# A change to a kernel

A Trainium2 kernel in Tile. Each change is traced through the code before it is run; then its result is given, and at the end why.

## The inputs

From the reference program:

~~~python
D_MODEL = 1024
BATCH = 1
SEQ = 1024
DEPTH = 1
N_MIXERS = 2
N_A_LAYERS = (DEPTH + N_MIXERS - 1) // N_MIXERS
N_B_LAYERS = DEPTH // N_MIXERS
A_HEADS = D_MODEL // 128
A_HEAD_DIM = 128
A_V_DIM = 128
Q_RANK = 256
KV_RANK = 256
IDX_HEADS = 8
IDX_DIM = 64
TOPK_MAX = 256
Q_BLOCK = 128
A_IN = Q_RANK + KV_RANK + IDX_DIM + IDX_HEADS
NUM_BUCKETS = 32
MAX_DISTANCE = 128
G_HEADS = 4
G_KD = D_MODEL // 2
G_VD = D_MODEL
G_DK = G_KD // G_HEADS
G_DV = G_VD // G_HEADS
G_RANK = 16
GATE_TAU = 16.0
CHUNK = 64
B_IN = 2 * G_KD + 2 * G_VD + G_RANK
D_FF = 2816
CONV_WIDTH = 3
EPS = 1e-6
kernel_name = "hybrid_dsa_gla_convffn"
_drawn_inputs = setup_inputs
def setup_inputs(seed: int = 0) -> dict:
    key = jax.random.key(seed)
    ks = iter(jax.random.split(key, 40))
    f32 = jnp.float32
    def w(shape, fan_in):
        return jax.random.normal(next(ks), shape, f32) * fan_in ** -0.5
    def gain(shape):
        return 1.0 + 0.05 * jax.random.normal(next(ks), shape, f32)
    def small(shape, s=0.02):
        return s * jax.random.normal(next(ks), shape, f32)
    nA, nB = N_A_LAYERS, N_B_LAYERS
    return {
        "x": jax.random.normal(next(ks), (BATCH, SEQ, D_MODEL), f32),
        "c": jax.random.normal(next(ks), (BATCH, D_MODEL), f32),
        "rel_bias": small((NUM_BUCKETS, A_HEADS), 0.2),
        "a_w_in": w((nA, D_MODEL, A_IN), D_MODEL),
        "a_g_cq": gain((nA, Q_RANK)),
        "a_g_ckv": gain((nA, KV_RANK)),
        "a_w_uq": w((nA, Q_RANK, A_HEADS * A_HEAD_DIM), Q_RANK),
        "a_w_uk": w((nA, A_HEADS, A_HEAD_DIM, KV_RANK), A_HEAD_DIM),
        "a_w_uv": w((nA, A_HEADS, KV_RANK, A_V_DIM), KV_RANK),
        "a_w_qi": w((nA, Q_RANK, IDX_HEADS * IDX_DIM), Q_RANK),
        "a_w_o": w((nA, A_HEADS * A_V_DIM, D_MODEL), A_HEADS * A_V_DIM),
        "b_w_in": w((nB, D_MODEL, B_IN), D_MODEL),
        "b_w_g2": w((nB, G_RANK, G_KD), G_RANK),
        "b_b_g": small((nB, G_KD)),
        "b_g_norm": gain((nB, G_VD)),
        "b_w_o": w((nB, G_VD, D_MODEL), G_VD),
        "ada_w": w((DEPTH, D_MODEL, 6 * D_MODEL), D_MODEL),
        "ada_b": small((DEPTH, 6 * D_MODEL)),
        "g_mix": gain((DEPTH, D_MODEL)),
        "g_ffn": gain((DEPTH, D_MODEL)),
        "f_w_in": w((DEPTH, D_MODEL, 2 * D_FF), D_MODEL),
        "f_conv_w": w((DEPTH, CONV_WIDTH, D_FF), CONV_WIDTH),
        "f_conv_b": small((DEPTH, D_FF)),
        "f_w_out": w((DEPTH, D_FF, D_MODEL), D_FF),
        "g_final": gain((D_MODEL,)),
    }
def setup_inputs(seed=0):
    import zlib
    import numpy as np
    out = dict(_drawn_inputs(seed))
    spreads = {}
    factors = {'rel_bias': 4.442, 'a_g_cq': 4.461, 'a_g_ckv': 3.092, 'g_mix': 3.35, 'f_conv_b': 6.658}
    for name, (base, spread) in spreads.items():
        noise = np.random.default_rng([zlib.crc32(name.encode()), seed]).standard_normal(out[name].shape)
        drawn = base * np.exp(spread * noise) if base else spread * noise
        out[name] = __import__('jax').numpy.asarray(drawn.astype(out[name].dtype))
    for name, factor in factors.items():
        out[name] = (out[name] * factor).astype(out[name].dtype)
    return out
~~~

## The kernel

This version passes the check below. Parts that the changes do not touch are left out, as marked.

~~~python
import heapq
import math
from contextlib import ExitStack
import numpy as np
import concourse.bass as bass
import concourse.tile as tile
from concourse import mybir
F = mybir.dt.float32
R = mybir.dt.float32r
U = mybir.dt.uint32
BF = mybir.dt.bfloat16
AF = mybir.ActivationFunctionType
OP = mybir.AluOpType
T, D, P = 1024, 1024, 128
NT, KD = T // P, D // P
H, HD, RANK = 8, 128, 256
IH, ID = 8, 64
A_IN = 584
NSEL = 256
DFF = 2816
NF = DFF // P
EPS = 1e-6
MASKED = -1.0e30
NEAR = 2 * P
NSLOT = 35
PASSES = 5
FILL_A = 4
FILL_1 = (3, 8, 13, 18, 23, 28)
FILL_2 = (0, 2, 4, 6, 8, 10)
SPLIT = 6
STEPS_D = (0, 2, 4, 6, 8, 10, 12, 14, 16, 18)
STEEP = 2.0 ** 26
TOPK_STEPS = 26
ADA_AT, ADA_STEP = 10, 0.9
ON_ACT = (5, 7)
WO_AT = (24, 32, 38, 41, 44, 46, 48, 49)
I32 = mybir.dt.int32
LATER = (1.5, 3.0, 1.5)
LEAD = 2
D_LAG = 3
APART = 5
END_DVE = {(1, 0), (1, 1), (3, 0), (3, 1), (5, 0), (5, 1), (7, 1)}
END_LATER = (0.6, 1.9, 0.9, 1.4)
LOAD_AT = (3, 3)
FO_AT = (2, 4, 7)
def body(ctx, tc, a):
    nc = tc.nc
    pe, act, dve, pool = nc.tensor, nc.scalar, nc.vector, nc.gpsimd
    const = ctx.enter_context(tc.tile_pool(name="const", bufs=1))
    big_pool = ctx.enter_context(tc.tile_pool(name="big", bufs=2))
    slots = ctx.enter_context(tc.tile_pool(name="slots", bufs=NSLOT))
    dram = ctx.enter_context(tc.tile_pool(name="dram", bufs=1, space=bass.MemoryType.DRAM))
    ctx.enter_context(tc.manual_schedule())
    psum_ctx = ctx.enter_context(ExitStack())
    psum = psum_ctx.enter_context(tc.tile_pool(name="psum", bufs=4, space=bass.MemoryType.PSUM))
    def big(shape, dt, name):
        return big_pool.tile(shape, dt, name=name, tag="big")
    def slot(shape, dt, name):
        return slots.tile(shape, dt, name=name, tag="slot")
    def bank2(name):
        return psum.tile([P, 1024], F, name=name, tag="ps")
    def col(n, name, dt=F):
        return const.tile([P, n], dt, name=name)
    def cyc(n, name, bufs, dt=F):
        return const.tile([P, n], dt, name=name, tag=name, bufs=bufs)
    def split(dst_h, dst_l, src, low):
        act.copy(dst_h, src)
        low.tensor_tensor(dst_l, src, dst_h.bitcast(F), op=OP.subtract)
    def three(out, lh, ll, rh, rl, first, last):
        pe.matmul(out, lh, rh, start=first, stop=False)
        pe.matmul(out, lh, rl, start=False, stop=False)
        pe.matmul(out, ll, rh, start=False, stop=last)
    def pipelined(units, order):
        depth = max(lag for _, lag in order)
        for r in range(len(units) + depth):
            for s, lag in order:
                if 0 <= r - lag < len(units):
                    units[r - lag][s]()
    small = const.tile([P, 8 + 48 + 16 + 4 + 22 * 4 + 6 + 8], F, name="small")
    nc.sync.dma_start(small, a["small"])
    c_t = small[:, 0:8]
    adab = small[:, 8:56]
    gmix = small[:, 56:64]
    gffn = small[:, 64:72]
    gcq = small[:, 72:74]
    gckv = small[:, 74:76]
    convw = small[:, 76:142]
    convb = small[:, 142:164]
    zval = small[:, 164:170]
    iota8 = small[:, 170:178]
    ident = const.tile([P, P], F, name="ident")
    nc.sync.dma_start(ident, a["ident"])
    misc, misc_end = slot([P, 1024], F, "misc"), [0]
    def mis(n, dt=F):
        o = misc_end[0]
        misc_end[0] = o + n
        v = misc[:, o:o + n]
        return v if dt == F else v.bitcast(dt)
    tri = mis(P)
    ones = const.tile([P, P], F, name="ones")
# ... lines 101 to 105 left out
    def ada_load(m, k):
        w = slot([P, 1024], F, f"ada{m}_{k}")
        nc.sync.dma_start(w, a["ada_w"][k * P:(k + 1) * P, m * D:(m + 1) * D])
        return w
    def ada_step(acc, w, k):
        if k == 0:
            dve.tensor_scalar(acc, w, cond[:, 0:1], None, op0=OP.mult)
        else:
            dve.scalar_tensor_tensor(acc, w, cond[:, k:k + 1], acc, op0=OP.mult, op1=OP.add)
    def ada_cols(acc, m, name):
        ps = bank2("adac")
        for k in range(KD):
            pe.matmul(ps[:, k:k + 1], acc[:, k * P:(k + 1) * P], ones[:, 0:1], start=True, stop=True)
        out = col(8, name)
        dve.tensor_tensor(out, ps[:, 0:8], adab[:, m * 8:(m + 1) * 8], op=OP.add)
        return out
    def ada_row(acc, m, name):
        row = slot([P, 1024], F, name)
        nc.sync.dma_start(row, bass.AP(tensor=a["ada_b"].tensor, offset=a["ada_b"].offset + m * D,
                                       ap=[[0, P], [1, D]]))
        ps = bank2("adar")
        for j in range(2):
            pe.matmul(ps[:, j * 512:(j + 1) * 512], ones, acc[:, j * 512:(j + 1) * 512], start=True, stop=True)
        dve.tensor_tensor(row, ps, row, op=OP.add)
        return row
    def ada_all(m):
        acc = slot([P, 1024], F, f"acc{m}")
        for k in range(KD):
            ada_step(acc, ada_load(m, k), k)
        return acc
    ada = {}
    def ada_piece(m, k):
        if k == 0:
            ada[m] = slot([P, 1024], F, f"acc{m}")
        ada_step(ada[m], ada_load(m, k), k)
    def rstd(ss, n, width, name):
        t = cyc(width, name, 4)
        dve.tensor_scalar(t, ss, 1.0 / n, EPS, op0=OP.mult, op1=OP.add)
        r = cyc(width, name + "r", 4)
        pool.tensor_tensor(r, t, mhalf.to_broadcast([P, width]), op=OP.pow)
        return r
    def bc(cols):
        return cols[:, :, None].to_broadcast([P, cols.shape[-1], P])
    def norm(src):
        ss = cyc(1, "ss", 4)
        xn = slot([P, 1024], F, "xn")
        act.activation(xn, src, AF.Square, accum_out=ss)
        rs = rstd(ss, D, 1, "rx")
        dve.tensor_scalar(xn, src, rs, None, op0=OP.mult)
        return xn
    def modulate_t(xn, amul, shift, out_h, out_l, low):
        ps = bank2("xt")
        for k in range(KD):
            pe.transpose(ps[:, k * P:(k + 1) * P], xn[:, k * P:(k + 1) * P], ident)
        t = slot([P, KD, P], F, "ht")
        dve.tensor_tensor(t, ps.rearrange("p (k t) -> p k t", k=KD), bc(amul), op=OP.mult)
        dve.tensor_tensor(t, t, bc(shift), op=OP.add)
        split(out_h, out_l, t, low)
    x_in, xns, hts = {}, {}, {}
    def load_x(t):
        x_in[t] = slot([P, 1024], F, f"x{t}")
        nc.sync.dma_start(x_in[t], a["x"][t * P:(t + 1) * P, :])
    def to_ht(t):
        ps = bank2("xt")
        for k in range(KD):
            pe.transpose(ps[:, k * P:(k + 1) * P], xns[t][:, k * P:(k + 1) * P], ident)
        hts[t] = slot([P, KD, P], R, "h_h"), slot([P, KD, P], R, "h_l")
        split(*hts[t], ps.rearrange("p (k t) -> p k t", k=KD), dve)
# ... lines 174 to 194 left out
    for k in range(KD):
        act.activation(win_h[:, k], win[k], AF.Copy, scale=a_m[:, k:k + 1])
        dve.scalar_tensor_tensor(win_l[:, k], win[k], a_m[:, k:k + 1], win_h[:, k].bitcast(F),
                                 op0=OP.mult, op1=OP.subtract)
    acc_sh = slot([P, 1024], F, "acc0")
    sh_row = slot([P, A_IN], F, "shrow")
    def shift_row():
        sh_m = ada_cols(acc_sh, 0, "sh_m")
        part = slot([P, A_IN], F, "part")
        for k in range(KD):
            if k == 0:
                dve.tensor_scalar(part, win[k], sh_m[:, 0:1], None, op0=OP.mult)
            else:
                dve.scalar_tensor_tensor(part, win[k], sh_m[:, k:k + 1], part, op0=OP.mult, op1=OP.add)
        return part
    def shift_row2(part):
        ps = bank2("shr")
        pe.matmul(ps[:, 0:256], ones, part[:, 0:256], start=True, stop=True)
        pe.matmul(ps[:, 512:840], ones, part[:, 256:584], start=True, stop=True)
        act.copy(sh_row[:, 0:256], ps[:, 0:256])
        act.copy(sh_row[:, 256:584], ps[:, 512:840])
    cq_h, cq_l, ck_h, ck_l = {}, {}, {}, {}
    ki_h = slot([P, 1024], R, "kih")
# ... lines 218 to 222 left out
    def a_mm(t):
        h_h, h_l = hts[t]
        ps_a[t] = ps = bank2("win")
        for o0, c0, n in ((0, 0, 256), (512, 256, 328)):
            for k in range(KD):
                three(ps[:, o0:o0 + n], h_h[:, k], h_l[:, k], win_h[:, k, c0:c0 + n], win_l[:, k, c0:c0 + n],
                      k == 0, k == KD - 1)
    raws = {}
    def a_raw(t):
        ps = ps_a[t]
        raws[t] = raw = slot([P, A_IN], F, "raw")
        if t < 4:
            act.copy(raw[:, 0:256], ps[:, 0:256])
            act.copy(raw[:, 256:584], ps[:, 512:840])
        else:
            dve.tensor_tensor(raw[:, 0:256], ps[:, 0:256], sh_row[:, 0:256], op=OP.add)
            dve.tensor_tensor(raw[:, 256:584], ps[:, 512:840], sh_row[:, 256:584], op=OP.add)
    def a_norm(t):
        raw = raws[t]
        ss = cyc(2, "ss2", 4)
        cn_a[t] = cn = slot([P, 640], F, "cn")
        if t < 4:
            dve.tensor_tensor(raw, raw, sh_row, op=OP.add)
        act.activation(cn[:, 0:256], raw[:, 0:256], AF.Square, accum_out=ss[:, 0:1])
        act.activation(cn[:, 256:512], raw[:, 256:512], AF.Square, accum_out=ss[:, 1:2])
        rs = rstd(ss, RANK, 2, "rc")
        act.copy(cn[:, 512:640].rearrange("p (r j) -> p r j", r=2),
                 raw[:, None, 512:576].to_broadcast([P, 2, ID]))
        dve.tensor_scalar(cn[:, 0:256], raw[:, 0:256], rs[:, 0:1], None, op0=OP.mult)
        dve.tensor_scalar(cn[:, 256:512], raw[:, 256:512], rs[:, 1:2], None, op0=OP.mult)
        wi = cyc(IH, "wi", 2)
        dve.tensor_scalar(wi, raw[:, 576:584], c_w, None, op0=OP.mult)
        dve.scalar_tensor_tensor(w_abs[:, t], wi, -1.0, wi, op0=OP.mult, op1=OP.max)
        dve.tensor_scalar(w_sgn[:, t], wi, 0.0, 2.0, op0=OP.is_ge, op1=OP.mult)
        dve.tensor_scalar(w_sgn[:, t], w_sgn[:, t], -1.0, None, op0=OP.add)
    def a_ct(t):
# ... lines 259 to 264 left out
        for j in range(5):
            pe.transpose(pt[:, j * P:(j + 1) * P], cn[:, j * P:(j + 1) * P], ident)
        cs = slot([P, 4, P], F, "cs")
        for j, g in ((0, gcq), (2, gckv)):
# ... lines 269 to 273 left out
        ts = slice(t * P, (t + 1) * P)
        act.copy(ki_h[:, ts], pt[:, 512:640])
        dve.tensor_tensor(ki_l[:, ts], pt[:, 512:640], ki_h[:, ts].bitcast(F), op=OP.subtract)
    def load_w2(src, c0, name):
        w = slot([P, 2, 512], F, name)
        nc.sync.dma_start(w, src.rearrange("(k p) n -> p k n", p=P)[:, :, c0:c0 + 512])
        wh = slot([P, 2, 512], R, name + "h")
        wl = slot([P, 2, 512], R, name + "l")
        split(wh, wl, w, pool)
        return wh, wl
    w_now = {}
    def prep(key):
        name, g = key
        w_now[key] = load_w2(a[name], g * 512, f"{name}{g}")
    wq = []
    def early():
        wq.extend(load_w2(a["a_w_qi"], 0, "wqi"))
        prep(("w_uv", 0))
        prep(("w_uv", 1))
# ... lines 293 to 295 left out
    def a_in(t):
        if t < NT:
            xns[t] = norm(x_in[t])
# ... lines 299 to 341 left out
    a_raw(6)
    kt = big([P, H, T], F, "kt")
    vv = big([P, NT, H * HD], F, "vv")
    wq_h, wq_l = wq
    def unit_kq(name, g, h, dst, ch, cl, scale):
        wh, wl = w_now[name, g]
        ps = bank2("kp")
        for hf in range(2):
            for k in range(2):
                three(ps[:, hf * 512:(hf + 1) * 512], wh[:, k, h * P:(h + 1) * P], wl[:, k, h * P:(h + 1) * P],
                      ch[hf][:, k], cl[hf][:, k], k == 0, k == 1)
        if scale:
            act.activation(dst, ps, AF.Copy, scale=scale)
        else:
            act.copy(dst, ps)
    def unit_v(g, t):
        wh, wl = w_now["w_uv", g]
        ps = bank2("vp")
        for j in range(2):
            hf, o = divmod(t + j, 4)
            for k in range(2):
                sl = slice(o * P, (o + 1) * P)
                three(ps[:, j * 512:(j + 1) * 512], ck_h[hf][:, k, sl], ck_l[hf][:, k, sl],
                      wh[:, k], wl[:, k], k == 0, k == 1)
        act.copy(vv[:, t:t + 2, g * 512:(g + 1) * 512], ps.rearrange("p (j n) -> p j n", j=2))
    qt = {}
    fill = []
    for t0 in (0, 4):
# ... lines 370 to 372 left out
    for g in range(2):
        for h in range(4):
            fill.append((("w_ukt", g), lambda g=g, h=h: unit_kq("w_ukt", g, h, kt[:, 4 * g + h], ck_h, ck_l, None)))
    for g in range(2):
        for h in range(4):
            fill.append((("w_uq", g), lambda g=g, h=h: unit_kq("w_uq", g, h, qt[4 * g + h], cq_h, cq_l, HD ** -0.5)))
    keys = [("w_uv", 0), ("w_uv", 1), ("w_ukt", 0), ("w_ukt", 1), ("w_uq", 0), ("w_uq", 1)]
    def run_fill():
        key, f = fill.pop(0)
        f()
        i = keys.index(key)
        if all(k != key for k, _ in fill) and i + 3 < len(keys):
            prep(keys[i + 3])
    qi = [slot([P, 1024], R, f"qi{h}") for h in range(IH)]
    def q_idx(hf):
        t0 = 256 if hf == 0 else 0
        for j in range(4):
            ps = bank2("qi")
# ... lines 391 to 395 left out
            v = slice(hf * 512 + t0, hf * 512 + 512)
            act.copy(ta[0:64, v], o[0:64])
            act.copy(tb[64:128, v], o[64:128])
            dve.tensor_tensor(ta[64:128, v], o[0:64], ta[0:64, v].bitcast(F), op=OP.subtract)
            dve.tensor_tensor(tb[0:64, v], o[64:128], tb[64:128, v].bitcast(F), op=OP.subtract)
# ... lines 401 to 404 left out
    ps = bank2("rb")
    pe.matmul(ps[0:H, 0:384], relb, oneh, start=True, stop=True)
    line = slot([H, 384], F, "line")
    act.copy(line, ps[0:H, 0:384])
    skew = dram.tile([H, P, 384], F, name="skew")
    nc.sync.dma_start(skew, line[:, None, :].to_broadcast([H, P, 384]))
# ... lines 411 to 427 left out
    def b_unit(t, h):
        n = (t + 1) * P
        n2 = max(n - 512, 256) if n > 512 else 0
        sc = score[t]
        ps = bank2("ix")
        q = qi[h][:, t * P:(t + 1) * P]
        for c0, w in ((0, min(n, 512)), (512, n2)):
            if w:
                pe.matmul(ps[:, c0:c0 + w], q, ki_h[:, c0:c0 + w], start=True, stop=False)
                pe.matmul(ps[:, c0:c0 + w], q, ki_l[:, c0:c0 + w], start=False, stop=True)
        rl = slot([P, 1024], F, "rl")
        act.activation(rl[:, :n], ps[:, :n], AF.Relu, scale=w_abs[:, t, h:h + 1])
        dve.scalar_tensor_tensor(sc[:, :n], rl[:, :n], w_sgn[:, t, h:h + 1], (sc if h else order)[:, :n],
                                 op0=OP.mult, op1=OP.add)
        if h == IH - 1:
            dve.tensor_tensor(sc[:, t * P:n], sc[:, t * P:n], tri, op=OP.add)
    def b_pair(t):
        score[t] = slot([P, 1024], F, f"score{t}")
        score[t + 1] = slot([P, 1024], F, f"score{t + 1}")
        return [lambda h=h, u=u: b_unit(u, h) for h in range(IH) for u in (t, t + 1)]
    def exact(tiles, thr):
        m = len(tiles)
        b = mis(m, U)
        cand = mis(m, U)
# ... lines 452 to 456 left out
        def count(op, lim):
            for i, t in enumerate(tiles):
                n = (t + 1) * P
                s = lim if isinstance(lim, float) else lim[:, i:i + 1]
                dve.tensor_scalar(eq[:, :n], score[t][:, :n], s, 0.0, op0=op, op1=OP.add,
                                  accum_out=cnt[:, i:i + 1])
        count(OP.is_ge, 0.0)
        dve.tensor_scalar(b.bitcast(I32), cnt, float(NSEL), -1.0, op0=OP.is_ge, op1=OP.add)
# ... lines 465 to 482 left out
    def topk(tiles, passes):
        m = len(tiles)
        small_end.append(misc_end[0])
        misc_end[0] = small_end[0]
# ... lines 487 to 513 left out
        def count(out, share=False):
            if share:
                dve.tensor_scalar(nthr, thr, -1.0, None, op0=OP.mult)
                for i, t in enumerate(tiles):
                    if t in ON_ACT:
                        n = (t + 1) * P
                        jk = slot([P, 1024], F, "jk")
                        act.activation(jk[:, :n], score[t][:, :n], AF.Sign, bias=nthr[:, i:i + 1],
                                       accum_out=out[:, i:i + 1])
            for i, t in enumerate(tiles):
                n = (t + 1) * P
                if not (share and t in ON_ACT):
                    dve.tensor_scalar(junks[i % 2][:, :n], score[t][:, :n], thr[:, i:i + 1], 0.0, op0=OP.is_ge, op1=OP.add,
                                      accum_out=out[:, i:i + 1])
                    yield
            if share:
                for i, t in enumerate(tiles):
                    if t in ON_ACT:
                        n = (t + 1) * P
                        dve.tensor_scalar(out[:, i:i + 1], out[:, i:i + 1], 0.5, n / 2.0, op0=OP.mult, op1=OP.add)
        def wide(mask):
            return mask[:, None, :].to_broadcast([P, 2, m])
        for it in range(passes):
            yield from count(cnt, True)
            dve.tensor_scalar(mge, cnt, float(NSEL), None, op0=OP.is_ge)
            dve.tensor_scalar(mlt, cnt, float(NSEL), None, op0=OP.is_lt)
            dve.copy_predicated(lo, wide(mge), pt)
            dve.copy_predicated(hi, wide(mlt), pt)
            if it + 1 < passes:
                dve.tensor_tensor(t1, lo[:, 1], hi[:, 1], op=OP.subtract)
                dve.reciprocal(t1, t1)
                dve.tensor_tensor(t2, hi[:, 0], lo[:, 0], op=OP.subtract)
                dve.tensor_tensor(t1, t1, t2, op=OP.mult)
# ... lines 547 to 557 left out
        dve.tensor_copy(t2, lo[:, 0])
        dve.copy_predicated(t2, mlt, hi[:, 0])
        steep = mis(m)
        dve.tensor_scalar(steep, sg, STEEP, None, op0=OP.mult)
        dve.tensor_tensor(t2, t2, steep, op=OP.mult)
        dve.tensor_scalar(t2, t2, -1.0, None, op0=OP.mult)
        best = mis(8 * m).rearrange("p (m e) -> p m e", e=8)
        for i, t in enumerate(tiles):
            n = (t + 1) * P
            pen = slot([P, 1024], F, "pen")
            act.activation(pen[:, :n], score[t][:, :n], AF.Relu, scale=steep[:, i:i + 1], bias=t2[:, i:i + 1])
            dve.scalar_tensor_tensor(pen[:, :n], score[t][:, :n], sg[:, i:i + 1], pen[:, :n],
                                     op0=OP.mult, op1=OP.subtract)
            dve.max(best[:, i], pen[:, :n])
            yield
        j8s = [mis(8), mis(8)]
        for i in range(m):
            j8 = j8s[i % 2]
            dve.scalar_tensor_tensor(j8, iota8, rank[:, i:i + 1], best[:, i], op0=OP.is_equal, op1=OP.mult,
                                     accum_out=thr[:, i:i + 1])
        dve.tensor_tensor(thr, thr, sg, op=OP.mult)
        yield from count(cnt)
        bad = mis(m)
        dve.tensor_scalar(bad, cnt, float(NSEL), None, op0=OP.not_equal)
        bads = mis(1)
        dve.tensor_reduce(out=bads, in_=bad, axis=mybir.AxisListType.X, op=OP.add)
        tot = const.tile([1, 1], F, name="tk_tot", tag="tk_tot")
        pool.tensor_reduce(out=tot, in_=bads, axis=mybir.AxisListType.C, op=OP.add)
        toti = const.tile([1, 1], I32, name="tk_toti", tag="tk_toti")
        dve.tensor_copy(toti, tot)
        some = dve.value_load(toti[0:1, 0:1], min_val=0, max_val=P * m)
        with tc.If(some != 0):
            exact(tiles, thr)
        for i, t in enumerate(tiles):
            n = (t + 1) * P
            dve.tensor_scalar(score[t][:, :n], score[t][:, :n], thr[:, i:i + 1], MASKED, op0=OP.is_lt, op1=OP.mult)
    half = col(1, "half")
    pool.memset(half, 0.5)
    dens = mis(6)
    nc.sync.dma_start(dens, a["dens"])
    o_sb = {}
    po_t = {}
    rsum_t = {}
    mns, near = {}, []
    def load_near():
        for i in range(2):
            near.append(slot([P, 4, NEAR], F, f"near{i}"))
            nc.sync.dma_start(near[i], bass.AP(tensor=skew.tensor, offset=skew.offset + 4 * i * P * 384 + 127,
                                               ap=[[383, P], [P * 384, 4], [1, NEAR]]))
    def make_mn(t, i):
        mns[t, i] = mn = slot([P, 4, NEAR], F, "mn")
        nb = near[i]
        if t < 2:
            if t == 1:
                pool.tensor_copy(mn[:, :, :P], nb[:, :, :P])
            j0 = 0 if t == 0 else P
            pool.tensor_tensor(mn[:, :, j0:j0 + P], nb[:, :, P:], tri[:, None, :].to_broadcast([P, 4, P]), op=OP.add)
        else:
            n = (t + 1) * P
            pool.tensor_tensor(mn, nb, score[t][:, None, n - NEAR:n].to_broadcast([P, 4, NEAR]), op=OP.add)
    def small_d(t, h):
        n = (t + 1) * P
        st = {}
        def qk():
            st["ps"] = ps = bank2("sm")
            pe.matmul(ps[:, 0:n], qt[h][:, t * P:n], kt[:, h, 0:n], start=True, stop=True)
            st["lg"] = lg = slot([P, 1024], F, "lg")
            mx = cyc(2, "mx", 4)
            dve.tensor_tensor_reduce(out=lg[:, :n], in0=ps[:, :n], in1=mns[t, h // 4][:, h % 4, :n], scale=-1.0,
                                     scalar=3.0e38, op0=OP.add, op1=OP.min, accum_out=mx[:, 0:1])
            rs = cyc(2, "rsm", 4)
            act.activation(lg[:, :n], lg[:, :n], AF.Exp, bias=mx[:, 0:1], scale=-1.0, accum_out=rs[:, 0:1])
            st["rs"] = rs
            if h == 0:
                o_sb[t] = slot([P, H, HD], F, f"o{t}")
        def tr():
            for k in range(t + 1):
                pe.transpose(st["ps"][:, 512 + k * P:512 + (k + 1) * P], st["lg"][:, k * P:(k + 1) * P], ident)
            act.copy(st["lg"][:, 512:512 + n], st["ps"][:, 512:512 + n])
            dve.reciprocal(st["rs"][:, 1:2], st["rs"][:, 0:1])
        def pv():
            po = st["ps"][:, 0:HD]
            for k in range(t + 1):
                pe.matmul(po, st["lg"][:, 512 + k * P:512 + (k + 1) * P], vv[:, k, h * HD:(h + 1) * HD],
                          start=k == 0, stop=k == t)
            act.activation(o_sb[t][:, h], po, AF.Copy, scale=st["rs"][:, 1:2])
        return qk, tr, pv
    def interleave(work, gen, steps, first=0):
        done = 0
        for i, f in enumerate(work):
            f()
            while gen is not None and done < (i + 1 - first) * steps / (len(work) - first):
                done += 1
                if next(gen, 0) == 0:
                    gen = None
        return gen
    def drain(gen):
        if gen is not None:
            for _ in gen:
                pass
    smalls = [[small_d(t, h) for t in range(2)] for h in range(H)]
    def emit(h, stage):
        return [smalls[h][t][stage] for t in range(2)] if 0 <= h < H else []
    def with_fills(work, at):
        out = []
        for i, f in enumerate(work):
            out += [f] + [run_fill] * at.count(i)
        return out
    for f in with_fills(b_pair(2) + b_pair(4), FILL_1):
        f()
    search = topk(tuple(range(2, SPLIT)), PASSES)
    work = with_fills(b_pair(6), FILL_2)
    nfill = 16 - FILL_A - len(FILL_1) - len(FILL_2)
    def make_small():
        for h in range(H):
            qt[h] = slot([P, T], F, f"q{h}")
        load_near()
        for t in range(2):
            for i in range(2):
                make_mn(t, i)
    work += [run_fill] * nfill + [make_small]
    for h in range(H + 2):
        work += emit(h - 2, 2)
        work += [run_fill] * (h < H)
        work += emit(h - 1, 0)
        work += emit(h - 1, 1)
    drain(interleave(work, search, TOPK_STEPS))
    def stages_d(t, h):
        n = (t + 1) * P
        nn = min(n, NEAR)
        far = n - nn
        st = {}
        def qk():
            pl = bank2("l")
            for c0 in range(0, n, 512):
                w = min(512, n - c0)
                pe.matmul(pl[:, c0:c0 + w], qt[h][:, t * P:(t + 1) * P], kt[:, h, c0:c0 + w], start=True, stop=True)
            mn = mns[t, h // 4][:, h % 4]
            lg = slot([P, 1024], F, "lg")
            st["lg"] = lg
            mx = cyc(2, "mx", 4)
            dve.tensor_tensor_reduce(out=lg[:, far:n], in0=pl[:, far:n], in1=mn[:, :nn], scale=-1.0, scalar=3.0e38,
                                     op0=OP.add, op1=OP.min, accum_out=mx[:, 0:1])
            m = mx[:, 0:1]
            if far:
                dve.tensor_tensor_reduce(out=lg[:, :far], in0=pl[:, :far], in1=score[t][:, :far], scale=-1.0,
                                         scalar=mx[:, 0:1], op0=OP.add, op1=OP.min, accum_out=mx[:, 1:2])
                m = mx[:, 1:2]
            if h == 0:
                rsum_t[t] = cyc(H, "rsum", 4)
            act.activation(lg[:, :n], lg[:, :n], AF.Exp, bias=m, scale=-1.0, accum_out=rsum_t[t][:, h:h + 1])
        def tr():
            lg = st["lg"]
            pt = bank2("pt")
            for k in range(t + 1):
                pe.transpose(pt[:, k * P:(k + 1) * P], lg[:, k * P:(k + 1) * P], ident)
            st["p"] = slot([P, 1024], F, "ptb")
            act.copy(st["p"][:, :n], pt[:, :n])
        def pv():
            if h == 0:
                po_t[t] = bank2("o")
            po = po_t[t]
            for k in range(t + 1):
                pe.matmul(po[:, h * HD:(h + 1) * HD], st["p"][:, k * P:(k + 1) * P], vv[:, k, h * HD:(h + 1) * HD],
                          start=k == 0, stop=k == t)
        def fin():
            if h == H - 1:
                po = po_t[t]
                rinv = cyc(H, "rinv", 2)
                dve.reciprocal(rinv, rsum_t[t])
                o_sb[t] = slot([P, H, HD], F, f"o{t}")
                dve.tensor_tensor(o_sb[t], po.rearrange("p (h v) -> p h v", h=H),
                                  rinv[:, :, None].to_broadcast([P, H, HD]), op=OP.mult)
        return [qk, tr, pv, fin]
    units = [stages_d(t, h) for t in range(2, NT) for h in range(H)]
    wo = []
    def prep_wo(gt_m):
        k = len(wo)
        w = slot([P, 1024], F, f"wo{k}")
        nc.sync.dma_start(w, a["w_o"][k * P:(k + 1) * P, :])
        pool.tensor_tensor(w, w, gt_m, op=OP.mult)
        wh = slot([P, 1024], R, f"woh{k}")
        wl = slot([P, 1024], R, f"wol{k}")
        split(wh, wl, w, pool)
        wo.append((wh, wl))
    side = {}
    def at(r, f):
        side.setdefault(r, []).append(f)
    r = ADA_AT
    for m, nm in ((2, "gt_m"), (3, "sh_f"), (4, "sc_f"), (5, "gt_f")):
        for k in range(KD):
            at(int(r), lambda m=m, k=k: ada_piece(m, k))
            r += ADA_STEP
        done = ada_row if m in (2, 5) else ada_cols
        at(int(r) + 3, lambda m=m, nm=nm, done=done: ada.__setitem__(nm, done(ada[m], m, nm)))
    for r in WO_AT:
        at(r, lambda: prep_wo(ada["gt_m"]))
    for t in range(NT):
        for i in range(2):
            if t >= 2:
                at(max(0, 8 * (t - 2) + 4 * i - 6), lambda t=t, i=i: make_mn(t, i))
    search = topk(tuple(range(SPLIT, NT)), PASSES)
    for r in range(len(units) + 3):
        if search is not None and r in STEPS_D:
            for _ in range(STEPS_D.count(r)):
                next(search, 0)
        if r == max(STEPS_D) + 1:
            drain(search)
            search = None
        for f in side.get(r, []):
            f()
        for s, lag in ((0, 0), (1, 1), (2, 2), (3, 3)):
            if 0 <= r - lag < len(units):
                units[r - lag][s]()
    a_f = col(8, "a_f")
    dve.scalar_tensor_tensor(a_f, ada["sc_f"], 1.0, gffn, op0=OP.add, op1=OP.mult)
    ada["a_f"] = a_f
    sh_f = ada["sh_f"]
    x1 = {}
    x_r = {}
    hm = {}
    ost, xn1 = {}, {}
    def load_xr(t):
        x_r[t] = slot([P, 1024], F, f"xr{t}")
        nc.sync.dma_start(x_r[t], a["x"][t * P:(t + 1) * P, :])
    def w0(t):
        if t == 0:
            load_xr(0)
        if t + 1 < NT:
            load_xr(t + 1)
        pt = bank2("ot")
        for k in range(KD):
            pe.transpose(pt[:, k * P:(k + 1) * P], o_sb[t][:, k], ident)
        o_h = slot([P, KD, P], R, "o_h")
        o_l = slot([P, KD, P], R, "o_l")
        ost[t] = o_h, o_l
        split(o_h, o_l, pt.rearrange("p (k t) -> p k t", k=KD), dve)
    def w1(t):
        o_h, o_l = ost[t]
        ps = bank2("wo")
        for j in range(2):
            js = slice(j * 512, (j + 1) * 512)
            for k in range(KD):
                three(ps[:, js], o_h[:, k], o_l[:, k], wo[k][0][:, js], wo[k][1][:, js], k == 0, k == KD - 1)
        x1[t] = x_r[t]
        dve.tensor_tensor(x1[t], ps, x_r[t], op=OP.add)
        xn1[t] = norm(x1[t])
    comb = {}
    def comb_big(names):
        t = big([P, 4, 4, 512], R, "comb")
        for i, nm in enumerate(names):
            h, l = t[:, 2 * i], t[:, 2 * i + 1]
            comb[nm] = (lambda k, h=h: h[:, k]), (lambda k, l=l: l[:, k]), h, l
    def w2a(t, halves):
        hf, o = divmod(t, 4)
        hm[t] = g = slot([P, KD, P], F, f"hm{t}")
        for k in range(KD):
            pe.transpose(halves[k // 4][:, k % 4], xn1[t][:, k * P:(k + 1) * P], ident)
        for i in range(2):
            ks = slice(4 * i, 4 * i + 4)
            dve.tensor_tensor(g[:, ks], halves[i], bc(ada["a_f"][:, ks]), op=OP.mult)
        dve.tensor_tensor(g, g, bc(sh_f), op=OP.add)
    def w2b(t):
        hf, o = divmod(t, 4)
        g = hm[t]
        plain, other = ("b11", "s4") if hf == 0 else ("b22", "s3")
        sl = slice(o * P, (o + 1) * P)
        base = g[:, 4 * hf:4 * hf + 4]
        ph, plo = comb[plain][2][:, :, sl], comb[plain][3][:, :, sl]
        act.copy(ph, base)
        oh, olo = comb[other][2][:, :, sl], comb[other][3][:, :, sl]
        diff = slot([P, 4, P], F, "diff")
        dve.tensor_tensor(diff, g[:, 4 - 4 * hf:8 - 4 * hf], base, op=OP.subtract)
        act.copy(oh, diff)
        pool.tensor_tensor(plo, base, ph.bitcast(F), op=OP.subtract)
        pool.tensor_tensor(olo, diff, oh.bitcast(F), op=OP.subtract)
    raw, pair, fo = {}, {}, {}
    def load_up(c, j):
        raw[c, j] = w = slot([P, 2, 4, P], F, f"fw{c}_{j}")
        nc.sync.dma_start(w, a["f_w_in"][c, :, j].rearrange("p (h k m) -> p h k m", h=2, k=4))
    def blk(n, k):
        return n, k
    prods = [
        (blk(1, 1), None, None, "s4"),
# ... lines 842 to 849 left out
    def prep_sum(c, i):
        b0, b1, op, _ = prods[i]
        pair[c, i] = None
        if b1 is None:
            wsum[c, i] = raw[c, b0[0]][:, b0[1]]
        else:
            wsum[c, i] = ring[:, nsum[0] % 2]
            nsum[0] += 1
            pool.tensor_tensor(wsum[c, i], raw[c, b0[0]][:, b0[1]], raw[c, b1[0]][:, b1[1]], op=op)
    def prep_split(c, i):
        if (c, i) not in pair:
            prep_sum(c, i)
        pair[c, i] = w = slot([P, 2, 4, P], R, f"pr{c}_{i}")
        split(w[:, 0], w[:, 1], wsum[c, i], pool)
    def load_down(c):
        fo[c] = [slot([P, 1024], F, f"fo{c}")]
        nc.sync.dma_start(fo[c][0], a["f_w_out"][c * P:(c + 1) * P, :])
    def scale_down(c):
        pool.tensor_tensor(fo[c][0], fo[c][0], ada["gt_f"], op=OP.mult)
    def prep_down(c):
        w = fo[c][0]
        wh = slot([P, 1024], R, f"foh{c}")
        wl = slot([P, 1024], R, f"fol{c}")
        split(wh, wl, w, pool)
        fo[c] = wh, wl
    ut, vt, st, gs, bank_of = {}, {}, {}, {}, {}
    def bank(name):
        return banks.tile([P, 512], F, name=name, tag="bk")
    def product(c, i):
        bank_of[c, i] = ps = bank(f"m{i}")
        w = pair[c, i]
        rh, rl = comb[prods[i][3]][:2]
        for k in range(4):
            three(ps, w[:, 0, k], w[:, 1, k], rh(k), rl(k), k == 0, k == 3)
    lo_t, hi_t = slice(0, 512), slice(512, 1024)
    def after(c, i):
        m = bank_of.get((c, i))
        if i == 1:
            vt[c] = slot([P, T], F, "v")
            act.copy(vt[c][:, hi_t], m)
            dve.tensor_tensor(vt[c][:, lo_t], bank_of[c, 0], vt[c][:, hi_t], op=OP.add)
        elif i == 2:
            ut[c] = slot([P, T], F, "u")
            act.copy(ut[c][:, lo_t], m)
        elif i == 3:
            u, v = ut[c], vt[c]
# ... lines 896 to 901 left out
        elif i == 5:
            u = ut[c]
            dve.tensor_tensor(u[:, lo_t], m, u[:, lo_t], op=OP.add)
            cw = [convw[:, j * NF + c:j * NF + c + 1] for j in range(3)]
            st[c] = s = slot([P, T], F, "conv")
            act.activation(s, u, AF.Identity, bias=convb[:, c:c + 1], scale=cw[2])
            def taps():
                dve.scalar_tensor_tensor(s[:, 1:], u[:, :T - 1], cw[1], s[:, 1:], op0=OP.mult, op1=OP.add)
                dve.scalar_tensor_tensor(s[:, 2:], u[:, :T - 2], cw[0], s[:, 2:], op0=OP.mult, op1=OP.add)
                act.activation(s, s, AF.Gelu)
            later(LATER[0], taps)
        elif i == 6:
            v = vt[c]
            dve.tensor_tensor(v[:, hi_t], m, v[:, hi_t], op=OP.add)
            def gate():
                s = st[c]
                dve.tensor_tensor(s, s, v, op=OP.mult)
                g_h = slot([P, T], R, "g_h")
                act.copy(g_h, s)
                def low():
                    g_l = slot([P, T], R, "g_l")
                    dve.tensor_tensor(g_l, s, g_h.bitcast(F), op=OP.subtract)
                    gs[c] = g_h, g_l
                later(LATER[2], low)
            later(LATER[1], gate)
    def down_unit(cs, t, j):
        ps = bank("dn")
        js = slice(j * 512, (j + 1) * 512)
        tt = slice(t * P, (t + 1) * P)
        for c in cs:
            three(ps, gs[c][0][:, tt], gs[c][1][:, tt], fo[c][0][:, js], fo[c][1][:, js], c == cs[0], c == cs[-1])
        dve.tensor_tensor(x1[t][:, js], ps, x1[t][:, js], op=OP.add)
    clock, events, serial = [0.0], [], [0]
    def later(dt, f):
        serial[0] += 1
        heapq.heappush(events, (clock[0] + dt, serial[0], f))
    def on_pe(dur, f):
        while events and events[0][0] <= clock[0]:
            heapq.heappop(events)[2]()
        f()
        clock[0] += dur
    fin = {}
    def square(t, j):
        if j == 0:
            fin[t] = slot([P, 1024], F, "y"), slot([P, 1024], F, "sq"), cyc(2, "ss2", 4), cyc(2, "rc", 4), cyc(2, "rcr", 4)
        y, sq, ss, m, _ = fin[t]
        js = slice(j * 512, (j + 1) * 512)
        act.activation(sq[:, js], x1[t][:, js], AF.Square, scale=D ** -0.5, accum_out=ss[:, j:j + 1])
        if (t, j) not in END_DVE:
            pool.tensor_tensor(y[:, js], x1[t][:, js], gfin[:, js], op=OP.mult)
    def finish(t):
        y, _, ss, m, rs = fin[t]
        pool.tensor_scalar(m[:, 0:1], ss[:, 0:1], ss[:, 1:2], EPS, op0=OP.add, op1=OP.add)
        pool.tensor_tensor(rs[:, 0:1], m[:, 0:1], mhalf, op=OP.pow)
        def scale():
            whole = t < NT - 1
            for js in [slice(0, D)] if whole else [slice(0, 512), slice(512, D)]:
                if (t, js.stop // 512 - 1) in END_DVE:
                    dve.scalar_tensor_tensor(y[:, js], x1[t][:, js], rs[:, 0:1], gfin[:, js], op0=OP.mult, op1=OP.mult)
                else:
                    act.activation(y[:, js], y[:, js], AF.Copy, scale=rs[:, 0:1])
                (nc.sync if whole or js.start else nc.scalar).dma_start(a["out"][t * P:(t + 1) * P, js], y[:, js])
        later(END_LATER[2 + t % 2], scale)
    comb_big(("b11", "s4"))
    comb_big(("b22", "s3"))
# ... lines 967 to 983 left out
    banks = ctx.enter_context(tc.tile_pool(name="banks", bufs=8, space=bass.MemoryType.PSUM))
    def two_banks():
        return [bank("xt").rearrange("p (k t) -> p k t", k=4) for _ in range(2)]
    sums = {}
    terms = {"s1": (0, 4), "s7": (4, 4), "s6": (0, 0)}
    def sum_tile(nm, o):
        if o == 0:
            sums[nm] = [slot([P, 2, 512], F, f"{nm}s{i}") for i in range(2)]
        sl = slice(o * P, (o + 1) * P)
        x, y = terms[nm]
        for i in range(2):
            dve.tensor_tensor(sums[nm][i][:, :, sl], hm[o][:, x + 2 * i:x + 2 * i + 2],
                              hm[4 + o][:, y + 2 * i:y + 2 * i + 2], op=OP.add)
    def sum_split(nm):
        h, lo = [], []
        for i in range(2):
            h.append(slot([P, 2, 512], R, f"{nm}h{i}"))
            lo.append(slot([P, 2, 512], R, f"{nm}l{i}"))
            act.copy(h[i], sums[nm][i])
            dve.tensor_tensor(lo[i], sums[nm][i], h[i].bitcast(F), op=OP.subtract)
        comb[nm] = (lambda k: h[k // 2][:, k % 2]), (lambda k: lo[k // 2][:, k % 2])
# ... lines 1005 to 1053 left out
    def run_plan(now):
        while plan and plan[0][0] <= now:
            _, _, f, arg = plan.pop(0)
            f(*arg)
    def steps(p):
        c, i = seq[p]
        q = p + LEAD
        for n in range(p, min(q + 2, len(seq))):
            if seq[n] not in summed:
                summed.add(seq[n])
                prep_sum(*seq[n])
        for n in range(p, min(q + 1, len(seq))):
            if seq[n] not in prepared:
                prepared.add(seq[n])
                prep_split(*seq[n])
        run_plan(7 * c + i)
    nd = 0
    apart = (NF - 2) * 2 * NT + 2 * APART
    for p, (c, i) in enumerate(seq):
# ... lines 1073 to 1076 left out
        if c == NF - 1:
            want = min(want, (NF - 2) * 2 * NT)
        while nd < want and downs[nd][0] in gs:
            on_pe(0.64, lambda: down_unit(downs[nd][:1], *downs[nd][1:]))
# ... lines 1081 to 1090 left out
    for t in range(NT):
        cs = [NF - 1] if t < APART else [NF - 2, NF - 1]
        for j in range(2):
            on_pe(0.64 * len(cs), lambda: down_unit(cs, t, j))
            later(END_LATER[0], lambda t=t, j=j: square(t, j))
        later(END_LATER[1], lambda t=t: finish(t))
# ... lines 1097 to 1099 left out
def _constants():
    dist = 255 - np.arange(384)
    n = np.maximum(dist, 0)
    ratio = np.log(np.maximum(n, 1).astype(np.float32) / np.float32(16)) / np.float32(math.log(8.0))
    large = np.minimum(16 + (ratio * 16).astype(np.int32), 31)
    bucket = np.where(n < 16, n, large)
    hot = (np.arange(32)[:, None] == bucket[None, :]).astype(np.float32)
    hot[31] -= 1.0
    tri = np.where(np.arange(P)[None, :] > np.arange(P)[:, None], MASKED, 0.0).astype(np.float32)
    return {"ident": np.eye(P, dtype=np.float32), "tri": tri, "onehot": hot, "dens": _quantiles()[1],
            "order": (-1.2e-38 * (1 + np.arange(T))).astype(np.float32)}
def _quantiles():
    n = (np.arange(2, NT)[None, :] * P + np.arange(P)[:, None] + 1).astype(np.float64)
    lo, hi = np.full(n.shape, -6.0), np.full(n.shape, 6.0)
    erf = np.vectorize(math.erf)
    for _ in range(50):
        mid = (lo + hi) / 2
        above = 0.5 * (1 - erf(mid / math.sqrt(2.0))) * n > NSEL
        lo, hi = np.where(above, mid, lo), np.where(above, hi, mid)
    d = n * np.exp(-lo * lo / 2) / math.sqrt(2 * math.pi)
    return lo.astype(np.float32), d.astype(np.float32)
def _arrays(i):
    c = np.ascontiguousarray
    def cols(v, n):
        return v.reshape(n, P).T
    small = np.concatenate([
        cols(i["c"][0], 8), cols(i["ada_b"][0], 48), cols(i["g_mix"][0], 8), cols(i["g_ffn"][0], 8),
        cols(i["a_g_cq"][0], 2), cols(i["a_g_ckv"][0], 2),
        cols(i["f_conv_w"][0].reshape(-1), 3 * NF), cols(i["f_conv_b"][0], NF), _quantiles()[0],
        np.tile(np.arange(8, dtype=np.float32), (P, 1))], axis=1)
    arrays = {
        "x": i["x"][0], "small": small, "ada_w": i["ada_w"][0], "ada_b": i["ada_b"][0],
        "rel_bias": i["rel_bias"], "a_w_in": i["a_w_in"][0], "a_w_qi": i["a_w_qi"][0],
        "w_uq": i["a_w_uq"][0],
        "w_ukt": i["a_w_uk"][0].transpose(2, 0, 1).reshape(RANK, H * HD),
        "w_uv": i["a_w_uv"][0].transpose(1, 0, 2).reshape(RANK, H * HD),
        "w_o": i["a_w_o"][0],
        "f_w_in": i["f_w_in"][0].reshape(KD, P, 2, NF, P).transpose(3, 1, 2, 0, 4).reshape(NF, P, 2, KD * P),
        "f_w_out": i["f_w_out"][0], "g_final": i["g_final"],
    }
    arrays.update(_constants())
    return {k: c(v) for k, v in arrays.items()}
def kernel(**inputs):
    import concourse.bacc as bacc
    from concourse.bass_utils import run_bass_kernel_spmd
    arrays = _arrays({k: np.asarray(v) for k, v in inputs.items()})
    nc = bacc.Bacc("TRN2", target_bir_lowering=False, num_devices=1)
    aps = {k: nc.dram_tensor(f"in_{k}", v.shape, mybir.dt.from_np(v.dtype), kind="ExternalInput").ap()
           for k, v in arrays.items()}
    aps["out"] = nc.dram_tensor("out_0", (T, D), F, kind="ExternalOutput").ap()
    with tile.TileContext(nc) as tc, ExitStack() as ctx:
        body(ctx, tc, aps)
    r = run_bass_kernel_spmd(nc, [{f"in_{k}": v for k, v in arrays.items()}], core_ids=[0])
    return r.results[0]["out_0"].reshape(1, T, D)
~~~

## The check

Each version is built for the chip and then run in the instruction-level simulator with its race detector on. The run must end, and the outputs must be finite and agree with the reference within bounds. A version can fail by a data race, a semaphore race, a deadlock, NaN or inf, wrong values, a read of memory that it has not written, or a refusal by the build. The simulator fills memory that was never written with NaN and refuses most reads of bytes that still belong to an earlier tile. Tile gives a tile its slot at its first write; tiles of one tag take their slots in the order in which the code first writes them, while other ready work may be reordered; a deadlock over slots is found when the kernel is built. The race detector takes semaphore waits and drains, with what follows from them, as order. Queue order serves between TensorE's matmuls and transposes, except in the row-tile case below; on another engine it does not order a compute instruction's write after an earlier compute instruction's read, whatever the distance. It also counts as data races, when nothing orders them, two engines on one PSUM bank and 32-partition quadrant, reads included; two matmuls from different row tiles of one tiling mode into one bank and quadrant; and two Pool instructions in which different Q7 cores both read or both write the same 16 partitions, the cores being counted from each operand's start partition. A wait on an engine's compute instruction covers its earlier compute instructions. Most reads of SBUF or PSUM bytes last written under another tensor's name are refused, padding included.

## Change 1, to the kernel above

~~~diff
--- before.py
+++ after.py
@@ -28,6 +28,7 @@
 FILL_1 = (3, 8, 13, 18, 23, 28)
 FILL_2 = (0, 2, 4, 6, 8, 10)
 SPLIT = 6
+LAGS = ((0, 0), (1, 2), (2, 3), (3, 4))
 STEPS_D = (0, 2, 4, 6, 8, 10, 12, 14, 16, 18)
 STEEP = 2.0 ** 26
 TOPK_STEPS = 26
@@ -615,32 +616,38 @@
         else:
             n = (t + 1) * P
             pool.tensor_tensor(mn, nb, score[t][:, None, n - NEAR:n].to_broadcast([P, 4, NEAR]), op=OP.add)
-    def small_d(t, h):
-        n = (t + 1) * P
+    def small_d(h):
         st = {}
+        at = ((0, 0, P), (1, P, 2 * P))
         def qk():
             st["ps"] = ps = bank2("sm")
-            pe.matmul(ps[:, 0:n], qt[h][:, t * P:n], kt[:, h, 0:n], start=True, stop=True)
+            for t, c0, n in at:
+                pe.matmul(ps[:, c0:c0 + n], qt[h][:, t * P:t * P + P], kt[:, h, 0:n], start=True, stop=True)
             st["lg"] = lg = slot([P, 1024], F, "lg")
             mx = cyc(2, "mx", 4)
-            dve.tensor_tensor_reduce(out=lg[:, :n], in0=ps[:, :n], in1=mns[t, h // 4][:, h % 4, :n], scale=-1.0,
-                                     scalar=3.0e38, op0=OP.add, op1=OP.min, accum_out=mx[:, 0:1])
-            rs = cyc(2, "rsm", 4)
-            act.activation(lg[:, :n], lg[:, :n], AF.Exp, bias=mx[:, 0:1], scale=-1.0, accum_out=rs[:, 0:1])
-            st["rs"] = rs
+            st["rs"] = rs = cyc(4, "rsm", 4)
+            for t, c0, n in at:
+                dve.tensor_tensor_reduce(out=lg[:, c0:c0 + n], in0=ps[:, c0:c0 + n],
+                                         in1=mns[t, h // 4][:, h % 4, :n], scale=-1.0,
+                                         scalar=3.0e38, op0=OP.add, op1=OP.min, accum_out=mx[:, t:t + 1])
+            for t, c0, n in at:
+                act.activation(lg[:, c0:c0 + n], lg[:, c0:c0 + n], AF.Exp, bias=mx[:, t:t + 1], scale=-1.0,
+                               accum_out=rs[:, t:t + 1])
             if h == 0:
-                o_sb[t] = slot([P, H, HD], F, f"o{t}")
+                for t in range(2):
+                    o_sb[t] = slot([P, H, HD], F, f"o{t}")
         def tr():
-            for k in range(t + 1):
+            for k in range(3):
                 pe.transpose(st["ps"][:, 512 + k * P:512 + (k + 1) * P], st["lg"][:, k * P:(k + 1) * P], ident)
-            act.copy(st["lg"][:, 512:512 + n], st["ps"][:, 512:512 + n])
-            dve.reciprocal(st["rs"][:, 1:2], st["rs"][:, 0:1])
+            act.copy(st["lg"][:, 512:896], st["ps"][:, 512:896])
+            dve.reciprocal(st["rs"][:, 2:4], st["rs"][:, 0:2])
         def pv():
-            po = st["ps"][:, 0:HD]
-            for k in range(t + 1):
-                pe.matmul(po, st["lg"][:, 512 + k * P:512 + (k + 1) * P], vv[:, k, h * HD:(h + 1) * HD],
-                          start=k == 0, stop=k == t)
-            act.activation(o_sb[t][:, h], po, AF.Copy, scale=st["rs"][:, 1:2])
+            for t, c0, n in at:
+                po = st["ps"][:, t * P:t * P + HD]
+                for k in range(t + 1):
+                    pe.matmul(po, st["lg"][:, 512 + c0 + k * P:512 + c0 + (k + 1) * P],
+                              vv[:, k, h * HD:(h + 1) * HD], start=k == 0, stop=k == t)
+                act.activation(o_sb[t][:, h], po, AF.Copy, scale=st["rs"][:, 2 + t:3 + t])
         return qk, tr, pv
     def interleave(work, gen, steps, first=0):
         done = 0
@@ -655,9 +662,9 @@
         if gen is not None:
             for _ in gen:
                 pass
-    smalls = [[small_d(t, h) for t in range(2)] for h in range(H)]
+    smalls = [small_d(h) for h in range(H)]
     def emit(h, stage):
-        return [smalls[h][t][stage] for t in range(2)] if 0 <= h < H else []
+        return [smalls[h][stage]] if 0 <= h < H else []
     def with_fills(work, at):
         out = []
         for i, f in enumerate(work):
@@ -676,11 +683,11 @@
             for i in range(2):
                 make_mn(t, i)
     work += [run_fill] * nfill + [make_small]
-    for h in range(H + 2):
-        work += emit(h - 2, 2)
+    for h in range(H + 3):
         work += [run_fill] * (h < H)
         work += emit(h - 1, 0)
-        work += emit(h - 1, 1)
+        work += emit(h - 2, 1)
+        work += emit(h - 3, 2)
     drain(interleave(work, search, TOPK_STEPS))
     def stages_d(t, h):
         n = (t + 1) * P
@@ -757,7 +764,7 @@
             if t >= 2:
                 at(max(0, 8 * (t - 2) + 4 * i - 6), lambda t=t, i=i: make_mn(t, i))
     search = topk(tuple(range(SPLIT, NT)), PASSES)
-    for r in range(len(units) + 3):
+    for r in range(len(units) + LAGS[-1][1]):
         if search is not None and r in STEPS_D:
             for _ in range(STEPS_D.count(r)):
                 next(search, 0)
@@ -766,7 +773,7 @@
             search = None
         for f in side.get(r, []):
             f()
-        for s, lag in ((0, 0), (1, 1), (2, 2), (3, 3)):
+        for s, lag in LAGS:
             if 0 <= r - lag < len(units):
                 units[r - lag][s]()
     a_f = col(8, "a_f")
~~~

### Trace

1. Hunks in order.
   - Constants: `LAGS = ((0, 0), (1, 2), (2, 3), (3, 4))` is added.
   - `small_d(h)` now handles query tiles 0 and 1 together: one `ps` (tag "ps", two banks), one `lg` (tag "slot"), one `mx` (tag "mx", 2 columns), and one "rsm" tile that goes from 2 to 4 columns with 4 bufs.
   - `smalls`/`emit`: one entry per head instead of two.
   - The work loop: `range(H + 3)`, order fill, qk(h-1), tr(h-2), pv(h-3).
   - The D loop runs `len(units) + LAGS[-1][1]` rounds, so 48 + 4 = 52, and uses `LAGS`: tr lag 2, pv lag 3, fin lag 4.

2. Column layout of `small_d`. `at = ((0, 0, P), (1, P, 2 * P))` puts logits at 0:128 (t=0) and 128:384 (t=1), all in bank 0 of the tile. `range(3)` transposes read `lg` blocks 0, 1, 2 and fill `ps` 512:896, all in bank 1. `act.copy(st["lg"][:, 512:896], ...)` reads exactly those three blocks. In pv, t=0 takes 512:640 with `vv[:, 0]`; t=1 takes 640:768 with `vv[:, 0]` and 768:896 with `vv[:, 1]`. Block 1 is t=1 against keys 0:128 and block 2 is keys 128:256, so the pairing is right. Columns 384:512 of `lg` and `ps` are neither written nor read.

3. Scalars. `mx[:, t:t + 1]` holds min of the negated logits per tile, and Exp with scale -1 takes the same column as bias. Sums go to `rs` columns 0 and 1; `dve.reciprocal(st["rs"][:, 2:4], st["rs"][:, 0:2])` fills 2 and 3; the final scale reads `2 + t`. Every column is written before its read. `mns[t, h // 4][:, h % 4, :n]` needs 128 columns for t=0 and 256 for t=1; `make_mn` writes 0:128 for t=0, and both halves for t=1. The tensor inputs of the reduce are one PSUM and one SBUF operand, which the Trainium skill's PSUM page allows (one PSUM tensor input).

4. Does any accumulation group lose its bits? In qk both matmuls are single groups with start and stop. In pv, t=0 is one matmul into 0:128. For t=1 the k=0 start clears bank 0's bits, not data, and k=1 accumulates into 128:256. The t=0 group has finished by then, so nothing is overwritten. The old logits in these columns are overwritten by the start matmuls.

5. Does ACT read `po` of t=0 in bank 0 while PE writes t=1 in the same bank? The lines are `act.activation(o_sb[t][:, h], po, ...)` inside the t loop, followed by the t=1 matmuls. The addresses are disjoint, yet the Trainium skill (PSUM page) states that a different address in one bank and quadrant still collides. Tile tracks overlap by bank within one tensor and makes the second engine wait. Both views come from one tile `st["ps"]`, so the t=1 matmuls wait for ACT. The same tracking puts qk's DVE reads of bank 0 before pv's writes. Closed by that bank-level dependency.

6. PSUM slots in the work loop: four "ps" tiles. At round h, the fill finds sm(h-2) and sm(h-3) live, making 3. qk(h-1) finds sm(h-2), sm(h-3), and a fill bank whose `act` evacuation is already issued; three held tiles with sm(h-1). Would a fixed rotation hang? With order fill2, sm1, fill3, sm2, the tile sm2 is the fourth after sm0, while pv(0) follows qk(2). Tile, however, allocates from the free pool. Phase D confirms this: `po_t[t] = bank2("o")` is held over eight heads while "l" and "pt" are taken each round, impossible under rotation. fill2's bank is free by then, so qk(2) gets it.

7. Loop ends. h=0 runs the fill for `qt[0]`; h=1 runs qk(0), after that fill; h=3 runs fill 3, qk(2), tr(1), pv(0). h=8 runs qk(7), tr(6), pv(5); h=9 tr(7), pv(6); h=10 pv(7). All 24 stages run. "rsm" is held from qk to pv: three heads at most, against 4 bufs. "mx" ends inside qk.

8. "slot" tiles in the work loop, 35 available, held in program order. `lg` reaches 3 (before: 2). Taking `junks` as two slots (those lines are left out of `topk`) and 4 slots for each of cq and w_uq:
   - h=4 at qk(3): misc 1, near 2, mn 4, scores 6, o 2, q 5, w_uq1 2, cq 4, lg 3, junks 2 = 31, plus one pen or jk = 32.
   - h=7 at the fill: misc 1, near 2, mn 2, scores 6, o 2, q 8, w 2, cq 4, lg 2, junks 2 = 31, plus one = 32.
   
   Three remain. Ki, qi and `order` end with `b_pair(6)`, which precedes. Left-out lines could hold a further slot; nothing printed after them shows one kept here.

9. Slots in phase D. `lg` is held from qk(u) to tr(u), two rounds later: 3 at the allocation, plus one `ptb`; at the `ptb` allocation two `lg` and two `ptb`. So peak 4, before it was 3.
   - r=15: misc 1, near 2, qt 8, scores 5, o 3, mn 3, lg/ptb 4, ada 2, junks 2, jk or pen 1 = 31.
   - r=18: scores 4, o 3, two ada accumulators and a weight; misc 1, near 2, qt 8, mn 3, lg/ptb 3, junks 2, one more = 30.
   - r=38: near 1, qt 8, scores 2, o 6, mn 2, lg/ptb 3, acc5 1, gt_m 1, wo 4 = 28; `prep_wo` adds 3 for 31, then `w` goes and mn(7,1) enters at 31; near leaves and lg enters at 31.
   - r=41: 27 before the side work, at most 30. r=44 and r=46: 26 + 3 = 29. r=49: 25 + 3 = 28.
   
   With the three left in step 8, the build would need a fourth unseen persistent slot to stall.

10. PSUM slots in phase D. fin(t,7) runs at index+4; pv(t+1,0) at index+1+3, the same round and just before it. Two "o" tiles then exist, as under the old lags (both at index+3). "l" is read by DVE in the qk stage and "pt" by ACT in the tr stage, both issued earlier, so two slots serve them. `ada_row` and `ada_cols` evacuate at once. No allocation waits on a later instruction.

11. Other D data. `rsum` spans qk(t,0) to fin(t,7) and overlaps only the next t: two of 4 bufs. The last fin is r = 47 + 4 = 51, inside 52 rounds, and precedes `w0`, so `o_sb[7]` exists. The second search drains at r=19, while score 6 is first read by `make_mn` at r=26. The extra lag only delays the tr, pv and fin stages; semaphores follow data dependencies and no explicit one is touched.

12. Space. "rsm" grows by at most 4 × 8 = 32 bytes per partition; slots and big stay put. The const total cannot be formed because definitions are left out, so the growth alone is judged small.

13. Weighing. Layout, indices, accumulation and scalar columns come out exact. The riskiest new access is the t=1 PV matmul in the bank from which ACT reads t=0; one tile holds both, so bank tracking orders them. Next is the added `lg` slot, with three of 35 left by the printed count, and the PSUM hold of three tiles against four. The forecast is a pass; the residual risk is a slot deadlock through tiles in left-out lines.

Verdict before the run: it passes the check (chance of passing: 86 in 100).

### Result

The version passed the check.

## Why change 1 passed

A near version deadlocked:

~~~text
DeadlockException: Deadlock detected!
Tile kp_1984 (needed by I-1985, InstMatmult from kernel.py::71) is waiting for a slot of tag 'ps' of pool 'psum' (bufs=4); all of that tag's slots are held by sm_1917, sm_1925, sm_1962, sm_1969.
If the tiles on a line above must be live at the same time, raise bufs= for their tag or give some of them another tag.
  line 1151, in kernel: with tile.TileContext(nc) as tc, ExitStack() as ctx:
~~~

From that version to this one:

~~~diff
--- before.py
+++ after.py
@@ -617,30 +617,36 @@
             n = (t + 1) * P
             pool.tensor_tensor(mn, nb, score[t][:, None, n - NEAR:n].to_broadcast([P, 4, NEAR]), op=OP.add)
-    def small_d(t, h):
-        n = (t + 1) * P
+    def small_d(h):
         st = {}
+        at = ((0, 0, P), (1, P, 2 * P))
         def qk():
             st["ps"] = ps = bank2("sm")
-            pe.matmul(ps[:, 0:n], qt[h][:, t * P:n], kt[:, h, 0:n], start=True, stop=True)
+            for t, c0, n in at:
+                pe.matmul(ps[:, c0:c0 + n], qt[h][:, t * P:t * P + P], kt[:, h, 0:n], start=True, stop=True)
             st["lg"] = lg = slot([P, 1024], F, "lg")
             mx = cyc(2, "mx", 4)
-            dve.tensor_tensor_reduce(out=lg[:, :n], in0=ps[:, :n], in1=mns[t, h // 4][:, h % 4, :n], scale=-1.0,
-                                     scalar=3.0e38, op0=OP.add, op1=OP.min, accum_out=mx[:, 0:1])
-            rs = cyc(2, "rsm", 4)
-            act.activation(lg[:, :n], lg[:, :n], AF.Exp, bias=mx[:, 0:1], scale=-1.0, accum_out=rs[:, 0:1])
-            st["rs"] = rs
+            st["rs"] = rs = cyc(4, "rsm", 4)
+            for t, c0, n in at:
+                dve.tensor_tensor_reduce(out=lg[:, c0:c0 + n], in0=ps[:, c0:c0 + n],
+                                         in1=mns[t, h // 4][:, h % 4, :n], scale=-1.0,
+                                         scalar=3.0e38, op0=OP.add, op1=OP.min, accum_out=mx[:, t:t + 1])
+            for t, c0, n in at:
+                act.activation(lg[:, c0:c0 + n], lg[:, c0:c0 + n], AF.Exp, bias=mx[:, t:t + 1], scale=-1.0,
+                               accum_out=rs[:, t:t + 1])
             if h == 0:
-                o_sb[t] = slot([P, H, HD], F, f"o{t}")
+                for t in range(2):
+                    o_sb[t] = slot([P, H, HD], F, f"o{t}")
         def tr():
-            for k in range(t + 1):
+            for k in range(3):
                 pe.transpose(st["ps"][:, 512 + k * P:512 + (k + 1) * P], st["lg"][:, k * P:(k + 1) * P], ident)
-            act.copy(st["lg"][:, 512:512 + n], st["ps"][:, 512:512 + n])
-            dve.reciprocal(st["rs"][:, 1:2], st["rs"][:, 0:1])
+            act.copy(st["lg"][:, 512:896], st["ps"][:, 512:896])
+            dve.reciprocal(st["rs"][:, 2:4], st["rs"][:, 0:2])
         def pv():
-            po = st["ps"][:, 0:HD]
-            for k in range(t + 1):
-                pe.matmul(po, st["lg"][:, 512 + k * P:512 + (k + 1) * P], vv[:, k, h * HD:(h + 1) * HD],
-                          start=k == 0, stop=k == t)
-            act.activation(o_sb[t][:, h], po, AF.Copy, scale=st["rs"][:, 1:2])
+            for t, c0, n in at:
+                po = st["ps"][:, t * P:t * P + HD]
+                for k in range(t + 1):
+                    pe.matmul(po, st["lg"][:, 512 + c0 + k * P:512 + c0 + (k + 1) * P],
+                              vv[:, k, h * HD:(h + 1) * HD], start=k == 0, stop=k == t)
+                act.activation(o_sb[t][:, h], po, AF.Copy, scale=st["rs"][:, 2 + t:3 + t])
         return qk, tr, pv
     def interleave(work, gen, steps, first=0):
@@ -657,7 +663,7 @@
             for _ in gen:
                 pass
-    smalls = [[small_d(t, h) for t in range(2)] for h in range(H)]
+    smalls = [small_d(h) for h in range(H)]
     def emit(h, stage):
-        return [smalls[h][t][stage] for t in range(2)] if 0 <= h < H else []
+        return [smalls[h][stage]] if 0 <= h < H else []
     def with_fills(work, at):
         out = []
~~~

The tightest place is tag "ps", with `bufs=4`, in the loop `for h in range(H + 3)`. A tile from `bank2("sm")` lives from `qk` to `pv`. Each round emits the fill, then `qk` of h-1, `tr` of h-2 and `pv` of h-3. In the passing version `smalls = [small_d(h) for h in range(H)]` gives one "sm" tile per head. At the fill of h=3, heads 0 and 1 hold two tiles and the "kp" tile makes three. `qk(2)` then makes at most four, and `pv(0)` follows and releases one.

The near version shares that loop, which the diff between the two does not touch, but keeps `[small_d(t, h) for t in range(2)]`, two "sm" tiles per head. At the fill of h=3, heads 0 and 1 hold four, and their first `pv` comes after that fill. The message shows just this: `kp_1984` waits while `sm_1917`, `sm_1925`, `sm_1962` and `sm_1969` hold every slot. Placing it at h=3 is likely, since the message gives no round. The deciding rule, from the message, is that live tiles of a tag may not exceed its bufs. Merging the tiles is safe because `at` puts both tiles' logits in columns 0:384, their transposes go to 512:896, and Tile's bank tracking within the one tile orders the PV outputs that reuse 0:256.

The trace in hindsight. Step 6 decided it: at most three "sm" tiles and one "kp" tile share four slots, which is the limit that the near version broke. The pass settles the slot doubts of steps 8 to 10 and, for the simulator, the shared-bank doubt of step 5; on the chip that order is not run. Steps 8 and 9 rest on left-out lines: the two `junks` slots and whatever else `topk` and the omitted code keep live. Step 12 judged space by growth alone. Step 13 ranked the bank access above the PSUM slots, while the near version shows that the slots were the closer limit.

To carry over. When a software pipeline gains a round of lag between allocating a PSUM tile and its last read, count the tiles live at each allocation, with those of interleaved work under the same tag, against bufs. Count tiles per head, since one against two decided this case.
